# A change to a kernel

A Trainium2 kernel in raw Bass. Each change is traced through the code before it is run; then its result is given, and at the end why.

## The inputs

From the reference program:

~~~python
D_MODEL = 1024
BATCH = 1
SEQ = 256
DEPTH = 2
HEAD_DIM = 64
N_DIFF_HEADS = 4
DIFF_V_DIM = 2 * HEAD_DIM
DIFF_QK = N_DIFF_HEADS * 2 * HEAD_DIM
DIFF_WIDTH = N_DIFF_HEADS * DIFF_V_DIM
N_FOX_HEADS = 8
FOX_WIDTH = N_FOX_HEADS * HEAD_DIM
N_BUCKETS = 32
MAX_DISTANCE = 128
Q_BLOCK = 128
N_KEYS = 128
N_EXPERTS = N_KEYS * N_KEYS
PEER_HEADS = 8
PEER_TOPK = 16
PEER_QDIM = 256
PEER_HALF = PEER_QDIM // 2
TOKEN_BLOCK = 128
EPS = 1e-6
IN_SIZES = (DIFF_QK, DIFF_QK, DIFF_WIDTH, FOX_WIDTH, FOX_WIDTH, FOX_WIDTH, N_FOX_HEADS, D_MODEL, D_MODEL)
IN_WIDTH = sum(IN_SIZES)
N_META = 16
BLOCK = 128
MLA_HEADS = 4
Q_LORA = 256
KV_LORA = 256
QK_NOPE = 128
QK_ROPE = 64
QK_HEAD = QK_NOPE + QK_ROPE
V_HEAD = 128
MLA_WIDTH = MLA_HEADS * V_HEAD
RET_HEADS = 4
RET_HEAD = 128
RET_WIDTH = RET_HEADS * RET_HEAD
MIX_WIDTH = MLA_WIDTH + RET_WIDTH
IN_SIZES_2 = (Q_LORA, KV_LORA, QK_ROPE, RET_WIDTH, RET_WIDTH, RET_WIDTH, RET_WIDTH)
N_IN = sum(IN_SIZES_2)
ROPE_BASE = 10000.0
def setup_inputs(seed=0):
    out = dict(first_inputs(seed))
    for name, value in second_inputs(seed + 1).items():
        if name != "x":
            out[name + "_2"] = value
    return out
def setup_inputs(seed=0):
    import zlib
    import numpy as np
    out = dict(_drawn_inputs(seed))
    spreads = {}
    factors = {'norm2_g': 4.837,
     'q_a_norm_g_2': 6.656,
     'kv_a_norm_g_2': 2.85,
     'q_norm_g_2': 6.089,
     'k_norm_g_2': 6.881,
     'mla_out_norm_g_2': 3.222,
     'ret_norm_g_2': 5.749,
     'ret_norm_b_2': 5.63,
     'ffn_norm_g_2': 3.385}
    for name, (base, spread) in spreads.items():
        noise = np.random.default_rng([zlib.crc32(name.encode()), seed]).standard_normal(out[name].shape)
        drawn = base * np.exp(spread * noise) if base else spread * noise
        out[name] = __import__('jax').numpy.asarray(drawn.astype(out[name].dtype))
    for name, factor in factors.items():
        out[name] = (out[name] * factor).astype(out[name].dtype)
    return out
~~~

## The kernel

This version passes the check below. Parts that the changes do not touch are left out, as marked.

~~~python
import math
from contextlib import ExitStack
import numpy as np
import concourse.bass as bass
from concourse import mybir
ALU = mybir.AluOpType
ACT = mybir.ActivationFunctionType
AX = mybir.AxisListType
F32 = mybir.dt.float32
U32 = mybir.dt.uint32
P = 128
D = 1024
KC = D // P
SEQ = 256
META = 16
T2 = SEQ + META
# ... lines 17 to 36 left out
TILE = 4096
RING = 3
TILES1 = 18
# ... lines 40 to 47 left out
C1_N1, C1_N2, C1_SUB, C1_LAM, C1_BF, C1_LI, C1_FF, C1_KEY = 0, 8, 16, 17, 273, 274, 276, 340
NC1 = 596
C2_N1, C2_N2, C2_QA, C2_KVA, C2_QG, C2_KG, C2_MO, C2_RG, C2_RB, C2_KPE = 0, 8, 16, 18, 20, 22, 24, 28, 32, 36
NC2 = C2_KPE + KC * 64
K_ID, K_FLIP, K_MASK, K_IOTA, K_OH = 0, 128, 256, 512, 562
# ... lines 53 to 71 left out
def place1(n):
    if n in EARLY1:
        return RING + EARLY1.index(n)
    return n % RING if n < TILES1 else n % 2
# ... lines 76 to 152 left out
        at = units[1].index((1, f"dn{k}"))
# ... lines 154 to 161 left out
TILE_COLS2 = [TILE] * 5 + [3584] + [TILE] * 13 + [FC * P] * 8
# ... lines 163 to 170 left out
def last_order():
# ... lines 172 to 174 left out
    out, done, at = [], 0, 0.0
    for v, c in zip(beside, share):
        at += c
        while done < round(at / sum(share) * pieces):
            out.append("rows")
            done += 1
        out.append(v)
    for c in range(KC):
        if c < 2:
            out.append("rows")
        if c in EARLY:
            out.append(2)
        out.append(1)
    return out + [2] * (STEPS2 - len(EARLY)) + [3] * STEPS2
def program(nc, x_in, meta_in, ws, c1_in, c2_in, fin_g, rel, k1_in, k2_in, euv, out):
    with ExitStack() as ctx:
        def sem(name):
            return ctx.enter_context(nc.semaphore(name))
# ... lines 193 to 215 left out
        wring = sb("wring", [P, 2, TILE])
        xT = sb("xT", [P, KC, T2])
        fing = sb("fing", [P, KC])
        kst = sb("kst", [P, K_OH])
        ones = sb("ones", [P, 1])
        eps = sb("eps", [P, 4])
        ident = kst[:, K_ID:K_ID + P]
        flip = kst[:, K_FLIP:K_FLIP + P]
        mask = kst[:, K_MASK:K_MASK + 2 * P]
        iota = kst[:, K_IOTA:K_IOTA + CAND]
        zeros = eps[:, 2:3].to_broadcast([P, 512])
        with ExitStack() as first:
            sb = region(first, "first")
            cols = sb("cols", [P, NC1])
# ... lines 230 to 237 left out
            dqT, fqT, mgT = qm[:, 0:4, :], qm[:, 4:8, :], qm
            dkT, fkT = sb("dkT", [P, 4, SEQ]), sb("fkT", [P, 4, SEQ])
            dv, fv = sb("dv", [P, 2, 512]), sb("fv", [P, 2, 512])
            ydT, yfT = sb("ydT", [P, 4, P]), sb("yfT", [P, 4, P])
            logit_exp = sb("logit_exp", [P, 4, SEQ])
            nl, ex = logit_exp[:, 0:2, :], logit_exp[:, 2:4, :]
            foT = logit_exp[:, :, :].rearrange("p a n -> p (a n)").rearrange("p (c t) -> p c t", c=KC)
            raw = foT
            prob = sb("prob", [P, 4, SEQ])
            pr, pt = prob[:, 0:2, :], prob[:, 2:4, :]
            fox = prob[0:FH, :, :].rearrange("p a n -> p (a n)")[:, 0:5 * P].rearrange("p (a n) -> p a n", a=5)
            foxc = sb("foxc", [FH, SEQ])
# ... lines 250 to 262 left out
        vm, rvm = ([sb(f"{n}m_{l}", [META, 512]) for l in range(DEPTH)] for n in ("v", "rv"))
# ... lines 264 to 287 left out
        msoft = sb("msoft", [META, 3, MH * META])
        mcol = sb("mcol", [META, 4, MH])
        if used["first"] > used["second"]:
            sb("spare", [P, used["first"] - used["second"]])
        cosR, sinR = (k2st[:, c:c + T2] for c in (K2_CR, K2_SR))
        cosM, sinM = (k2st[0:64, c:c + T2] for c in (K2_CM, K2_SM))
        mask2 = k2st[:, K2_MASK:K2_MASK + T2]
# ... lines 295 to 313 left out
        with ExitStack() as late:
            sb = tensors(late)
            wlate = sb("wlate", [P, LATE, TILE])
# ... lines 317 to 319 left out
            nl1, ex1, pr1 = (sb(n, [P, 2, T2]) for n in ("nl1", "ex1", "pr1"))
# ... lines 321 to 324 left out
        ring = [wring[:, 0, :], wring[:, 1, :], w3] + early
# ... lines 326 to 331 left out
        A = {n: sem(n) for n in PER_TILE}
        B = {n: sem(n) for n in PER_UNIT}
        b_step, b_cols = sem("b_step"), sem("b_cols")
        a_step, a_lam, a_lexp, a_cols = sem("a_step"), sem("a_lam"), sem("a_lexp"), sem("a_cols")
        u_free, v_free = sem("u_free"), sem("v_free")
        gelu_done, gate_exp, e_acc = sem("gelu_done"), sem("gate_exp"), sem("e_acc")
        diag_done, e_step, e_gmax, e_idx, e_x = (sem(n) for n in (
            "diag_done", "e_step", "e_gmax", "e_idx", "e_x"))
        w_full = [sem(f"w_full{i}") for i in range(RING + len(EARLY1))]
# ... lines 341 to 346 stand in the diff
        def window_order(lead, attend, experts, layer2):
            for s in attend(0):
                yield
            e = experts()
            for k in range(lead * TURN):
                next(e)
                yield
# ... lines 354 to 372 left out
        def tokens_of(tt):
            return slice(META + tt * P, META + (tt + 1) * P)
        class Tile:
            def __init__(self, u):
                self.u, self.l, self.tt = u, u // 2, u % 2
            def at(self, name, k):
                return self.u * PER_TILE[name] + k
            def wait(self, eng, name, k):
                eng.wait_ge(A[name], self.at(name, k))
            def inc(self, ins, name):
                ins.then_inc(A[name], 1)
            def filled(self, eng, group):
                self.wait(eng, "a_pj", GA[group] + 1)
            def evacuated(self, eng, group):
                sem_, k = FREED[group]
                self.wait(eng, sem_, k)
            def bank(self, group):
                return PA[(self.u * NG + GA[group]) % 2]
        class Unit:
            def __init__(self, v):
# ... lines 393 to 396 left out
                self.main = slice(0, P) if self.t else slice(META, T0)
                self.x = slice(T0, T2) if self.t else slice(0, T0)
                self.xmain = tokens_of(self.t)
# ... lines 400 to 404 left out
            def wait(self, eng, name, k):
                eng.wait_ge(B[name], self.at(name, k))
            def inc(self, ins, name):
                ins.then_inc(B[name], 1)
                self.made[name] = self.made.get(name, 0) + 1
            def q(self, group):
                return PLACE2[self.v, group]
            def filled(self, eng, group):
                eng.wait_ge(A["a_pj"], UNITS * NG + self.q(group) + 1)
# ... lines 414 to 429 left out
        def layer2_slot(n):
            if n < DEPTH * TILES2:
                slot = place1(UNITS * TILES1 + n)
                return ring[slot], w_full[slot], 16 * loads1(slot, UNITS * TILES1 + n + 1)
# ... lines 434 to 437 left out
            slot = place1(UNITS * TILES1 + k - LATE)
            return ring[slot], w_full[slot], 16 * (loads1(slot, UNITS * TILES1 + DEPTH * TILES2) + turn)
        def layer2_taken(n):
            v, i = divmod(n, TILES2)
            return UNITS * NG + Unit(v).q(TILE_LAST2[v // DEPTH][i]) + 1
        scratch = nc.dram_tensor("bias_scratch", [DH, 384], F32, kind="Internal")
# ... lines 444 to 457 stand in the diff
            for n in range(2 * DEPTH * TILES2):
                m = n - DEPTH * TILES2
                if n < 2:
                    sp.wait_ge(A["a_pj"], (UNITS - 1) * NG + GA[LAST_GROUP[TILES1 - 2 + n]] + 1)
                elif m < 0:
                    sp.wait_ge(A["a_pj"], layer2_taken(n - 2))
                elif m < LATE:
                    sp.wait_ge(e_x, 2 * UNITS)
                else:
                    sp.wait_ge(A["a_pj"], layer2_taken(n - LATE - 2))
# ... lines 468 to 470 left out
                sp.dma_start(w[:, 0:c], ws[DEPTH * TILES1 + n // TILES2 % DEPTH * TILES2 + i, :, 0:c]).then_inc(full, 16)
            for t in range(2):
                for k in range(0, KC, KC // 2):
                    sp.wait_ge(B["b_x"], Unit(2 * t + 1).at("b_x", 4 + k + KC // 2))
                    sp.dma_start(out[:, k:k + KC // 2, t * P:(t + 1) * P], xT[:, k:k + KC // 2, tokens_of(t)]).then_inc(out_full, 16)
            sp.wait_ge(out_full, 64)
        @block.tensor
        def _(pe):
            def attend(u):
                T = Tile(u)
                l, tt = T.l, T.tt
                n = (tt + 1) * P
                kcol = cols[:, C1_KEY:C1_KEY + 256].rearrange("p (a n) -> p a n", a=2)
                wff = cols[:, C1_FF:C1_FF + KC * FH].rearrange("p (k n) -> p k n", k=KC)
                def weights(t, kcs):
                    i = u * TILES1 + t
                    pe.wait_ge(w_full[place1(i)], 16 * loads1(place1(i), i + 1))
                    return ring[place1(i)].rearrange("p (k n) -> p k n", k=kcs)
                def group(name):
                    q = u * NG + GA[name] - 2
                    if q >= 0:
                        name_, k = FREED[GROUPS_A[q % NG]]
                        pe.wait_ge(A[name_], q // NG * PER_TILE[name_] + k)
                    return T.bank(name)
                def column_sums(name, squares, after, summed):
# ... lines 496 to 501 left out
                    T.inc(m, "a_pj")
                def spread(name, at, k, r):
# ... lines 504 to 507 left out
                    T.inc(m, "a_pj")
                def features(name, w, c0, act, kcs, arriving=None):
                    b = group(name)
                    for c in range(4):
                        for k in range(kcs):
                            if c == 0 and arriving and k in arriving[1]:
                                T.wait(pe, arriving[0], arriving[1][k])
                            m = pe.matmul(b[:, c * P:(c + 1) * P], w[:, k, (c0 + c) * P:(c0 + c + 1) * P], act[:, k, :],
                                          start=k == 0, stop=k == kcs - 1)
                    T.inc(m, "a_pj")
                def tokens(name, w):
# ... lines 519 to 521 left out
                    T.inc(m, "a_pj")
                def scores(i):
                    fo = i >= 2 * DH
                    if i == 0:
                        T.evacuated(pe, "dk")
# ... lines 527 to 529 left out
                    if i == 2 * DH:
                        T.evacuated(pe, "fk")
# ... lines 532 to 535 left out
                    q, k = (fqT, fkT) if fo else (dqT, dkT)
# ... lines 537 to 551 left out
                def values(v):
                    if v == 0:
                        T.evacuated(pe, "fv")
                    T.wait(pe, "a_pt", v + 1)
                    if T.at("a_or", v) > 0:
                        T.wait(pe, "a_or", v)
                    x, c = (dv, v) if v < DH else (fv, (v - DH) // 2)
                    for t in range(tt + 1):
                        m = pe.matmul(O[:, 0:P], x[:, t, c * P:(c + 1) * P], pt[:, v % 2, t * P:(t + 1) * P],
                                      start=t == 0, stop=t == tt)
# ... lines 562 to 571 stand in the diff
                features("dk", weights(1, KC), 0, hA, KC, ("a_h", {k: k + 1 for k in range(KC)}))
                yield
                tokens("dv", weights(2, KC))
                yield
                features("fq", weights(3, KC), 0, hA, KC)
                yield
                features("fk", weights(4, KC), 0, hA, KC)
                b = group("ff")
                pe.wait_ge(a_cols, 16 * (l + 1))
                for k in range(KC):
                    m = pe.matmul(b[0:FH, 0:P], wff[:, k, :], hA[:, k, :], start=k == 0, stop=k == KC - 1)
                T.inc(m, "a_pj")
                yield
                tokens("fv", weights(5, KC))
# ... lines 586 to 592 left out
                for i in range(MAPS + 2):
                    if i < MAPS:
                        scores(i)
                        if i % 4 == 0:
                            w = weights(6 + i // 4, KC)
# ... lines 598 to 601 left out
                        if i % 4 == 3:
                            T.inc(m, "a_pj")
# ... lines 604 to 608 left out
                w = weights(10, 4)
                T.wait(pe, "a_or", DH + FH)
                features("fo0", w, 0, yfT, 4)
                column_sums("dst", [(sqA[:, h, :], h) for h in range(DH)], {0: 3}, False)
                yield
                features("fo1", w, 4, yfT, 4)
                spread("dbc", 10, DH, 2)
                yield
                w = weights(11, 4)
                features("do0", w, 0, ydT, 4, ("a_y", {0: 1}))
                features("do1", w, 4, ydT, 4)
                yield
                features("out0", weights(12, KC), 0, mgT, KC, ("a_y", {0: 2, 4: 3}))
                yield
                features("out1", weights(13, KC), 0, mgT, KC)
                yield
                def queries(t, arriving=None):
                    features(f"wq{t}", weights(14 + t, KC), 0, raw, KC, arriving)
                def key_scores(t):
# ... lines 628 to 632 left out
                    T.inc(m, "a_pj")
                queries(0, ("a_xr", {0: 3, 4: 4}))
# ... lines 635 to 639 left out
                for hf in range(2):
                    b = group(f"hn{hf}")
                    for c in range(4):
                        m = pe.transpose(b[:, c * P:(c + 1) * P], raw[:, 4 * hf + c, :], ident)
                    T.inc(m, "a_pj")
# ... lines 645 to 654 left out
            def experts():
                for q in range(UNITS * GROUPS_TILE):
# ... lines 657 to 665 left out
                    if g == 0 and PE_ROWS[q]:
                        if u:
                            pe.wait_ge(e_x, 2 * u)
# ... lines 669 to 687 left out
            def layer2(v):
# ... lines 689 to 692 left out
                def weights(i, kcs, width=TILE):
                    w, full, n = layer2_slot(v * TILES2 + i)
                    pe.wait_ge(full, n)
                    return w[:, 0:width].rearrange("p (k n) -> p k n", k=kcs)
                def group(name):
                    q = U.q(name) - RING2
                    if q >= 0:
                        w, before = ORDER2[q]
                        Unit(w).evacuated(pe, before)
                    elif q == -RING2:
                        Tile(UNITS - 1).evacuated(pe, GROUPS_A[NG - 1])
                    elif q == 2 - RING2:
                        pe.wait_ge(e_x, 2 * (UNITS - 1))
                    return U.bank(name)
                def done(m):
                    m.then_inc(A["a_pj"], 1)
# ... lines 709 to 721 left out
                def key_spread(b, at):
                    for i in range(2):
                        if not t:
                            pe.matmul(b[:, i * T:i * T + META], stb[:, at + 4 + i:at + 5 + i].to_broadcast([P, P]), ident[:, 0:META],
# ... lines 726 to 737 left out
                def features(name, w, cs, act, kcs, m=P, arriving=None):
                    b = group(name)
                    for i, c in enumerate(cs):
                        for k in range(kcs):
                            if i == 0 and arriving and k in arriving[1]:
                                U.wait(pe, arriving[0], arriving[1][k])
                            x = pe.matmul(b[0:m, i * T:(i + 1) * T], w[:, k, c:c + m], act[:, k, 0:T], start=k == 0,
                                          stop=k == kcs - 1)
                    done(x)
# ... lines 747 to 765 left out
                def meta_scores():
# ... lines 767 to 769 left out
                    for h in range(MH):
                        o = b[0:META, h * META:(h + 1) * META]
                        pe.matmul(o, qn[:, h, 0:META], kn[:, h, 0:META], start=True, stop=False)
                        m = pe.matmul(o, qr[:, h, 0:META], kr[:, h, 0:META], start=False, stop=True)
# ... lines 774 to 907 left out
                features("kpe", cols2[:, C2_KPE:C2_KPE + KC * 64].rearrange("p (k n) -> p k n", k=KC), (0,), hB, KC, 64)
                yield
                w = weights(1, 1, 3584)
# ... lines 911 to 913 left out
                features("qnA", wq, (0, P), cq, 2)
                features("qnB", wq, (2 * P, 3 * P), cq, 2)
# ... lines 916 to 925 left out
                features("qrA", wq, (512, 576), cq, 2, 64)
                features("qrB", wq, (640, 704), cq, 2, 64)
                yield
                features("knA", wkv, (0, P), cq[:, 2:4, :], 2)
                features("knB", wkv, (2 * P, 3 * P), cq[:, 2:4, :], 2)
                yield
                tokens("v", wkv, 512, cq[:, 2:4, :], 2, main, P)
                if not t:
                    tokens("vm", wkv, 512, cq[:, 2:4, :], 2, slice(0, META), META)
                w = weights(2, KC)
# ... lines 936 to 954 left out
                if v == DEPTH:
                    pe.wait_ge(e_x, 2 * UNITS)
# ... lines 957 to 963 left out
                w = weights(3, KC)
                features("rkA", w, (0, P), hB, KC)
# ... lines 966 to 971 left out
                features("rkB", w, (2 * P, 3 * P), hB, KC)
# ... lines 973 to 975 left out
                w = weights(4, KC)
# ... lines 977 to 980 left out
                if not t:
                    tokens("rvm", w, 0, hB, KC, slice(0, META), META)
                w = weights(5, KC)
                features("rgA", w, (0, P), hB, KC)
# ... lines 985 to 994 left out
                features("rgB", w, (2 * P, 3 * P), hB, KC)
# ... lines 996 to 1014 left out
                w = weights(6, KC)
# ... lines 1016 to 1033 left out
                if not t:
                    features("outA", w, (0, P), yT, KC, P, ("b_y", {k: k + 1 for k in range(KC)}))
                    features("outB", w, (2 * P, 3 * P), yT, KC)
                yield
                w = weights(7, KC)
                features("outC", w, (0, P), yT, KC)
                features("outD", w, (2 * P, 3 * P), yT, KC)
                yield
                raw = "b_xr", {k: k + 1 for k in range(KC)}
                w = weights(8, KC)
                features("g0", w, (0, P), xr, KC, P, raw)
                column_sums("st2", both(hB, None), 2)
                yield
                features("u0", w, (2 * P, 3 * P), xr, KC)
# ... lines 1048 to 1050 left out
                for j in range(1, FC // 2):
                    w = weights(8 + j, KC)
                    features(f"g{j}", w, (0, P), hB, KC, P, ("b_h", {k: KC + k + 1 for k in range(KC)}) if j == 1 else None)
                    features(f"u{j}", w, (2 * P, 3 * P), hB, KC)
                    yield
                for c in range(KC):
                    w = weights(8 + FC // 2 + c, FC, FC * P)
                    first = ("b_act", {k: k // 2 + 1 for k in range(FC)}) if c == 0 else None
                    features(f"dn{c}", w, (0,), actT, FC, P, first)
# ... lines 1060 to 1067 left out
        def _(act):
            def attend(u):
                T = Tile(u)
                l, tt = T.l, T.tt
                n = (tt + 1) * P
                tx, own = tokens_of(tt), slice(tt * P, (tt + 1) * P)
                def out(name, dst, scale=1.0):
                    T.filled(act, name)
                    src = T.bank(name)[:]
                    if len(dst.shape) == 3:
                        src = src.rearrange("p (a n) -> p a n", a=dst.shape[1])
                    T.inc(act.activation(dst, src, ACT.Copy, scale=scale), "a_evac")
                def square(hf):
                    T.inc(act.activation(sqA[:, 4 * hf:4 * hf + 4, :], xT[:, 4 * hf:4 * hf + 4, tx], ACT.Square), "a_sq")
                def deviation(name):
                    T.filled(act, name)
                    b = T.bank(name)
                    act.activation(st[:, 1:2], b[:, 0:1], ACT.Identity, scale=1.0 / D, bias=eps[:, 0:1])
                    T.inc(act.activation(st[:, 0:1], b[:, 0:1], ACT.Sqrt, scale=1.0 / D, bias=eps[:, 0:1]), "a_evac")
                def exps(i):
# ... lines 1088 to 1090 left out
                    T.inc(act.activation(ex[:, i % 2, 0:n], nl[:, i % 2, 0:n], ACT.Exp, scale=-1.0,
# ... lines 1092 to 1099 left out
                    if v < DH:
                        i = act.activation(ydT[:, v, :], O[:, 0:P], ACT.Copy)
                    else:
                        r = slice(64 * (v % 2), 64 * (v % 2) + 64)
                        i = act.activation(yfT[r, (v - DH) // 2, :], O[r, 0:P], ACT.Copy)
                    T.inc(i, "a_or")
                if u == 0:
# ... lines 1107 to 1120 stand in the diff
                yield
                out("dv", dv[:, tt, :])
                yield
                out("fq", fqT, scale=0.125)
                yield
                out("fk", fkT[:, :, own])
                T.filled(act, "ff")
                T.inc(act.activation(fox[:, 0, :], T.bank("ff")[0:FH, 0:P], ACT.Identity, bias=cols[0:FH, C1_BF:C1_BF + 1]),
# ... lines 1129 to 1133 left out
                T.inc(act.activation(fox[:, 3, :], fox[:, 2, :], ACT.Exp, scale=-1.0), "a_misc")
# ... lines 1135 to 1139 left out
                for i in range(MAPS + 2):
                    if i < MAPS:
                        exps(i)
                        if i % 4 == 3:
                            name = f"gate{i // 4}"
                            T.filled(act, name)
                            T.inc(act.activation(gate[:, i - 3:i + 1, :].rearrange("p c t -> p (c t)"), T.bank(name)[:],
                                                 ACT.Tanh, scale=0.5), "a_evac")
# ... lines 1148 to 1155 left out
                T.inc(act.activation(st[:, 6:6 + DH], first_columns(T.bank("dst"), 0, DH, P), ACT.Sqrt, scale=1.0 / P, bias=eps[:, 0:1]),
# ... lines 1157 to 1164 left out
                def key_scores(t):
                    if u:
                        act.wait_ge(e_idx, PAIRS * (u - 1) + t + 2)
                    out(f"s{t}", keys[:, t, :], scale=st[:, 5:6])
                for hf in range(2):
                    T.wait(act, "a_x", hf + 1)
                    square(hf)
# ... lines 1172 to 1180 left out
                for hf in range(2):
                    out(f"hn{hf}", h2n[:, u % 2, hf * 512:(hf + 1) * 512], scale=st[:, 5:6])
# ... lines 1183 to 1193 left out
                if u == 1:
                    act.dma_start(cols[:, 0:NC1], c1_in[1, :, :]).then_inc(a_cols, 16)
# ... lines 1196 to 1215 left out
            def layer2(v):
# ... lines 1217 to 1220 left out
                n = T2 if t else T0
# ... lines 1222 to 1226 left out
                def copy(name, dst, src, scale=1.0):
                    U.inc(act.activation(dst, src, ACT.Copy, scale=scale), "b_evac")
                def deviation(name, k, first=False):
                    U.filled(act, name)
                    b = U.bank(name)
                    if first:
                        U.inc(act.activation(stb[:, 16:17], b[:, k * P:k * P + 1], ACT.Identity, scale=EPS / D, bias=eps[:, 3:4]), "b_m")
                        U.wait(act, "b_m", 1)
                        act.activation(stb[:, 155:156], b[:, 0:1], ACT.Identity, scale=1.0 / D, bias=stb[:, 16:17])
                        act.activation(stb[:, 152:153], b[:, 0:1], ACT.Sqrt, scale=1.0 / D, bias=stb[:, 16:17])
                    r = slice(1, k + 1) if first else slice(0, k)
                    act.activation(stb[:, 155 + r.start:155 + r.stop], first_columns(b, r.start, r.stop, P), ACT.Identity, scale=1.0 / D, bias=eps[:, 0:1])
                    U.inc(act.activation(stb[:, 152 + r.start:152 + r.stop], first_columns(b, r.start, r.stop, P), ACT.Sqrt, scale=1.0 / D, bias=eps[:, 0:1]),
                          "b_evac")
                def exps(h):
# ... lines 1242 to 1244 left out
                    U.inc(act.activation(ex[:, h % 2, 0:n], nl[:, h % 2, 0:n], ACT.Exp, scale=stb[:, 40 + h:41 + h],
# ... lines 1246 to 1257 left out
                def silu_gate(p):
                    name = f"rg{'AB'[p]}"
                    U.wait(act, "b_rg", p + 1)
                    U.inc(act.activation(sil[:, 2 * p:2 * p + 2, 0:T], (rot1 if t else rot0)[:, :, 0:T], ACT.Tanh, scale=0.5), "b_rt")
                if l == 0:
                    act.wait_ge(e_x, 2 * (3 + t))
# ... lines 1264 to 1267 left out
                for i in range(4):
                    if l:
                        Unit(v - 1).wait(act, "b_x", 4 + 2 * i + 2)
                    square(sqx[:, 2 * i:2 * i + 2, 0:T], xT[:, 2 * i:2 * i + 2, U.x])
                if l == 0:
                    for i in range(KC):
                        m = act.activation((sq2_1 if t else sq2_0)[:, i, :], xT[:, i, U.xmain], ACT.Square, scale=fing[:, i:i + 1])
                        if i % 2:
                            U.inc(m, "b_sq")
                deviation("st1", c, l == 0)
                yield
                for p in range(2):
# ... lines 1280 to 1285 left out
                    act.activation(cq[:, 2 * p, 0:T], b[:, 0, :], ACT.Copy, scale=col((C2_QA, C2_KVA)[p]))
                    copy(name, cq[:, 2 * p + 1, 0:T], b[:, 1, :], scale=col((C2_QA, C2_KVA)[p] + 1))
# ... lines 1288 to 1294 left out
                for p in range(2):
# ... lines 1296 to 1298 left out
                    copy(name, qn[:, 2 * p:2 * p + 2, 0:T], two(U.bank(name)), scale=gq[:, 0:1])
# ... lines 1300 to 1303 left out
                for s in range(c):
                    act.activation(stb[:, 18 + s:19 + s], b[:, (c + s) * P:(c + s) * P + 1], ACT.Sqrt, scale=1.0 / 256, bias=stb[:, 172 + s:173 + s])
                    m = act.activation(stb[:, 16 + s:17 + s], b[:, s * P:s * P + 1], ACT.Identity, scale=EPS / 256, bias=stb[:, 174 + s:175 + s])
                U.inc(m, "b_evac")
                for p in range(2):
# ... lines 1309 to 1311 left out
                    copy(name, qr[:, 2 * p:2 * p + 2, 0:T], two(U.bank(name), 64), scale=gq[0:64, 1:2])
# ... lines 1313 to 1321 left out
                copy("v", v1[:] if t else v0[l][:], U.bank("v")[:], scale=stb[:, 20:21])
                if not t:
                    U.filled(act, "vm")
                    copy("vm", vm[l][:], U.bank("vm")[0:META, :], scale=stb[0:META, 21:22])
# ... lines 1326 to 1328 left out
                for s in range(c):
                    act.activation(stb[:, 24 + 4 * s:28 + 4 * s], first_columns(b, 4 * s, 4 * s + 4, wide(9 * c)), ACT.Sqrt, scale=1.0 / QKH,
# ... lines 1331 to 1333 left out
                U.inc(act.activation(stb[:, 66:66 + 4 * c], stb[:, 58:58 + 4 * c], ACT.Sqrt, scale=1.0 / QKH, bias=eps[:, 0:1]),
# ... lines 1335 to 1342 left out
                if not t:
                    U.wait(act, "b_t", 1)
                    U.inc(act.activation(msoft[:, 0, :], PT[0:META, 0:MH * META], ACT.Copy), "b_pt")
# ... lines 1346 to 1371 left out
                U.inc(act.activation(stb[:, 90:90 + 4 * c], first_columns(U.bank("sm"), 0, 4 * c, wide(4 * c)), ACT.Sqrt, scale=1.0 / P, bias=eps[:, 0:1]),
# ... lines 1373 to 1377 left out
                for s in range(c):
                    m = act.activation(stb[:, 106 + 4 * s:110 + 4 * s], first_columns(U.bank("sr"), 4 * s, 4 * s + 4, wide(4 * c)), ACT.Sqrt, scale=1.0 / P,
# ... lines 1380 to 1383 left out
                for i in range(4):
                    U.wait(act, "b_x", i + 1)
                    square(hB[:, 2 * i:2 * i + 2, 0:T], xT[:, 2 * i:2 * i + 2, U.x])
# ... lines 1387 to 1394 left out
                U.inc(act.activation(gt[:, 0, :, 0:T], gs[:, :, 0:T], ACT.Tanh, scale=0.5), "b_gt")
                yield
                for j in range(1, FC // 2):
# ... lines 1398 to 1400 left out
                    U.inc(act.activation(gt[:, j % 2, :, 0:T], two(U.bank(f"g{j}")), ACT.Tanh, scale=0.5), "b_gt")
                    if j == 1 and v < 2 * DEPTH - 1:
                        U.wait(act, "b_h", 2 * KC)
                        act.dma_start(cols2[:, 0:NC2], c2_in[UNITS2[v + 1][1], :, :]).then_inc(b_cols, 16)
                    yield
                for i in range(KC):
                    yield
# ... lines 1408 to 1414 stand in the diff
                pass
        @block.vector
        def _(dve):
            tt_ = dve.tensor_tensor
            stt = dve.scalar_tensor_tensor
            settled = {"a": 0, "b": 0, "e": 0}
            def step(ins):
# ... lines 1422 to 1430 left out
            def attend(u):
                T = Tile(u)
                l, tt = T.l, T.tt
                n = (tt + 1) * P
                tx, own = tokens_of(tt), slice(tt * P, (tt + 1) * P)
                keyed = slice(P, 2 * P) if tt == 0 else slice(0, 2 * P)
                flat = lambda v: v.rearrange("p c t -> p (c t)")
                def root(group):
                    T.evacuated(dve, group)
                    step(dve.reciprocal(st[:, 2:3], st[:, 0:1]))
                    settle()
                    step(stt(st[:, 3:4], st[:, 1:2], -0.5, st[:, 2:3], ALU.mult, ALU.mult))
                    settle()
                    step(tt_(st[:, 4:5], st[:, 3:4], st[:, 2:3], ALU.mult))
                    settle()
                    T.inc(stt(st[:, 5:6], st[:, 4:5], 1.5, st[:, 2:3], ALU.add, ALU.mult), "a_r")
                def norm(group, gain):
                    T.filled(dve, group)
                    for c in range(KC):
                        T.inc(stt(hA[:, c, :], xT[:, c, tx], cols[:, gain + c:gain + c + 1], T.bank(group)[:, 0:P],
                                  ALU.mult, ALU.mult), "a_h")
                def gained(gain, hf):
                    gains = cols[:, gain + 4 * hf:gain + 4 * hf + 4].unsqueeze(2).to_broadcast([P, 4, P])
                    T.inc(tt_(raw[:, 4 * hf:4 * hf + 4, :], xT[:, 4 * hf:4 * hf + 4, tx], gains, ALU.mult), "a_xr")
                def logits(i):
# ... lines 1456 to 1459 left out
                    T.inc(dve.tensor_tensor_reduce(out=nl[:, i % 2, 0:n], in0=S[i % 2][:, 0:n], in1=b, scale=-1.0,
                                                   scalar=BIG, op0=ALU.add, op1=ALU.min,
                                                   accum_out=nmax[:, i % 2, 0:1]), "a_sr")
                def probs(i):
# ... lines 1464 to 1467 left out
                    if i < 2 * DH and i % 2:
                        step(dve.tensor_scalar(erec[:, p, 0:1], erec[:, p, 0:1], lam[:, 5:6], None, ALU.mult))
                        settle()
                        m = stt(pr[:, v % 2, 0:n], ex[:, p, 0:n], erec[:, p, 0:1], pr[:, v % 2, 0:n], ALU.mult, ALU.add)
                    else:
                        if v >= 2:
# ... lines 1474 to 1479 stand in the diff
                        o = C1_LAM + 128 * a
                        m = dve.tensor_tensor_reduce(out=junk[:, 64 * a:64 * a + 64], in0=cols[:, o:o + 64],
# ... lines 1482 to 1496 stand in the diff
                T.evacuated(dve, "dq")
                T.inc(tt_(dqT, dqT, T.bank("bc1")[:, 0:P].unsqueeze(1).to_broadcast([P, 4, P]), ALU.mult), "a_h")
                yield
                yield
                yield
                yield
# ... lines 1503 to 1506 left out
                if tt == 0:
# ... lines 1508 to 1510 left out
                    tt_(lam[:, 5:6], lam[:, 4:5], cols[:, C1_LI:C1_LI + 1], ALU.subtract)
                    step(tt_(lam[:, 6:7], cols[:, C1_SUB:C1_SUB + 1], cols[:, C1_LI + 1:C1_LI + 2], ALU.mult))
                T.wait(dve, "a_misc", 2)
                step(tt_(fox[:, 4, :], fox[:, 1, :], fox[:, 4, :], ALU.subtract))
                settle()
                T.inc(dve.tensor_tensor_scan(foxc[:, own], eps[0:FH, 1:2].to_broadcast([FH, P]), fox[:, 4, :],
# ... lines 1517 to 1523 stand in the diff
                        f = S[h // 2][:, 256 * (h % 2):256 * (h % 2) + 256]
                        m = tt_(bias[:, h, :], f, mask, ALU.add)
                    m.then_inc(setup_dve, 1)
                    dve.wait_ge(setup_dve, 1)
                yield
                for i in range(MAPS + 2):
# ... lines 1530 to 1545 left out
                for hf in range(2):
                    c = slice(4 * hf, 4 * hf + 4)
                    T.filled(dve, f"do{hf}")
                    T.inc(stt(flat(mgT[:, c, :]), flat(gate[:, c, :]), 1.0, T.bank(f"do{hf}")[:], ALU.add, ALU.mult), "a_do")
                    T.wait(dve, "a_do", hf + 1)
                    T.inc(tt_(mgT[:, c, :], mgT[:, c, :], foT[:, c, :], ALU.add), "a_y")
                yield
                for hf in range(2):
                    x = xT[:, 4 * hf:4 * hf + 4, tx]
                    T.filled(dve, f"out{hf}")
                    T.inc(stt(x, T.bank(f"out{hf}")[:].rearrange("p (c t) -> p c t", c=4), 0.5, x, ALU.mult, ALU.add), "a_x")
                    T.wait(dve, "a_x", hf + 1)
                    gained(C1_N2, hf)
                    yield
                yield
                root("st2")
# ... lines 1562 to 1588 left out
            def best_keys(k, h0=0, h1=2):
                u, t = divmod(k, PAIRS)
                Tile(u).evacuated(dve, f"s{t}")
# ... lines 1592 to 1640 left out
            def expert_sum(u):
                dve.wait_ge(v_free, pe_rows((u + 1) * GROUPS_TILE) + u + 1)
                for hf in range(2):
                    x = xT[:, 4 * hf:4 * hf + 4, tokens_of(u % 2)]
                    total = (S if u == UNITS - 1 else EA)[hf]
                    tt_(x, x, total[:].rearrange("p (c t) -> p c t", c=4), ALU.add).then_inc(e_x, 1)
            def sum_rows(q, first, last):
                for i in range(PE_ROWS[q], GB)[first:last]:
# ... lines 1649 to 1652 left out
                    if n == summed_rows(q // GROUPS_TILE * GROUPS_TILE):
                        if q:
                            dve.wait_ge(e_x, 2 * (q // GROUPS_TILE))
# ... lines 1656 to 1659 left out
            def experts():
                for q in range(TURNS_E * GROUPS):
                    k, g = divmod(q, GROUPS)
                    u = k // PAIRS
                    if q % GROUPS_TILE == 0:
                        Tile(u).evacuated(dve, "hn1")
# ... lines 1666 to 1669 left out
                    for i in range(GB):
# ... lines 1671 to 1673 left out
                        dve.tensor_tensor_reduce(out=r, in0=r, in1=h2n[:, u % 2, :],
                                                 scale=1.0, scalar=0.0, op0=ALU.mult, op1=ALU.add,
# ... lines 1676 to 1710 left out
            def layer2(v):
# ... lines 1712 to 1715 left out
                n = T2 if t else T0
# ... lines 1717 to 1725 left out
                def root(group, k):
                    U.evacuated(dve, group)
                    r, m, a, b = (stb[:, i:i + k] for i in (158, 155, 161, 164))
                    bstep(dve.reciprocal(r, stb[:, 152:152 + k]))
                    bsettle()
                    bstep(stt(a, m, -0.5, r, ALU.mult, ALU.mult))
                    bsettle()
                    bstep(tt_(b, a, r, ALU.mult))
                    if group == "st1":
                        dve.tensor_scalar(stb[:, 172:172 + c], m[:, 0:c], EPS, None, ALU.mult)
                        bstep(dve.tensor_scalar(stb[:, 174:174 + c], m[:, 0:c], EPS * EPS, None, ALU.mult))
                    bsettle()
                    U.inc(stt(stb[:, 167:167 + k], b, 1.5, r, ALU.add, ALU.mult), "b_r")
# ... lines 1739 to 1741 left out
                def gained(W, i):
                    W.inc(dve.tensor_scalar(hB[:, i, 0:T], xT[:, i, U.x], col(C2_N1 + i), None, ALU.mult), "b_h")
# ... lines 1744 to 1837 left out
                if l == 0:
                    dve.wait_ge(b_cols, 16 * (v + 1))
                    dve.wait_ge(e_x, 2 * (3 + t))
# ... lines 1841 to 1925 left out
                if not t:
                    centered("rvm", rvm[l][:], META, 2)
# ... lines 1928 to 1962 left out
                for i in range(4):
                    name = f"out{'ABCD'[i]}"
                    U.filled(dve, name)
                    x = xT[:, 2 * i:2 * i + 2, U.x]
                    U.inc(tt_(x, x, two(U.bank(name)), ALU.add), "b_x")
                    U.wait(dve, "b_x", i + 1)
                    for k in (2 * i, 2 * i + 1):
                        U.inc(dve.tensor_scalar(xr[:, k, 0:T], xT[:, k, U.x], col(C2_N2 + k), None, ALU.mult), "b_xr")
# ... lines 1971 to 1979 left out
                root("st2", c)
# ... lines 1981 to 2006 left out
                for i in range(KC):
                    U.filled(dve, f"dn{i}")
                    x = xT[:, i, U.x]
                    U.inc(stt(x, U.bank(f"dn{i}")[:, 0:T], 0.5, x, ALU.mult, ALU.add), "b_x")
                    if l == 0 and i:
# ... lines 2012 to 2014 left out
                        gained(Unit(v + 1), i - 1)
                        if i == KC - 1:
                            U.wait(dve, "b_x", 4 + KC)
                            gained(Unit(v + 1), i)
# ... lines 2019 to 2029 left out
        def _(pool):
# ... lines 2031 to 2037 left out
            for n in range(UNITS * SLOTS):
# ... lines 2039 to 2045 left out
                if ROWS <= n < ROWS + MORE:
                    pool.wait_ge(A["a_pj"], GA[LAST_GROUP[EARLY1[0] - 1]] + 1)
                elif ROWS - 2 * len(EARLY1) <= n < ROWS:
                    tile = EARLY1[(n - ROWS) // 2 + len(EARLY1)]
                    pool.wait_ge(A["a_pj"], GA[LAST_GROUP[tile]] + 1)
# ... lines 2051 to 2056 left out
def chunks(w, n):
    k = w.shape[0] // P
    return w.reshape(k, P, w.shape[1] // n, n).transpose(2, 1, 0, 3).reshape(w.shape[1] // n, P, k * n)
def padded(t):
    out = np.zeros(t.shape[:-1] + (TILE,), t.dtype)
    out[..., :t.shape[-1]] = t
    return out
def column(v, rows=P):
    return v.reshape(-1, rows).T
def layout_stream(a):
    tiles = []
    for l in range(DEPTH):
# ... lines 2069 to 2075 stand in the diff
        tiles.append(chunks(a["w_out"][l], 512))
        tiles.append(chunks(a["w_query"][l], 512))
    for l in range(DEPTH):
        w = a["w_in_2"][l]
        tiles.append(chunks(w[:, 0:512], 512))
        tiles.append(chunks(w[:, 576:2624], 512))
        q = a["w_q_b_2"][l].reshape(256, MH, QKH)
        q = np.concatenate([q[:, :, :P].reshape(256, -1), q[:, :, P:].reshape(256, -1)], axis=1)
        kv = a["w_kv_b_2"][l].reshape(256, MH, 2 * P)
        kv = np.concatenate([kv[:, :, :P].reshape(256, -1), kv[:, :, P:].reshape(256, -1)], axis=1)
        tiles.append(padded(np.concatenate([chunks(q, 768), chunks(kv, 1024)], axis=2)))
        tiles.append(chunks(a["w_out_2"][l], 512))
        gu = a["w_gate_up_2"][l].reshape(D, 2, DFF // 256, 256).transpose(0, 2, 1, 3).reshape(D, 2 * DFF)
        tiles.append(chunks(gu, 512))
        tiles.append(padded(chunks(a["w_down_2"][l], P)))
    return np.concatenate(tiles, axis=0)
def layout_cols1(a):
    out = np.zeros((DEPTH, P, NC1), np.float32)
    for l in range(DEPTH):
        o = out[l]
        o[:, C1_N1:C1_N1 + 8] = column(a["norm1_g"][l])
        o[:, C1_N2:C1_N2 + 8] = column(a["norm2_g"][l])
        o[:, C1_SUB] = a["diff_subln_g"][l]
        o[:, C1_LAM:C1_LAM + 256] = a["diff_lambda"][l].reshape(1, 256)
# ... lines 2100 to 2103 left out
        o[:, C1_FF:C1_FF + 64] = a["w_in"][l][:, 3072:3080].reshape(KC, P, FH).transpose(1, 0, 2).reshape(P, 64)
        o[:, C1_KEY:C1_KEY + 256] = a["sub_keys"][l].transpose(2, 0, 1).reshape(P, 256)
    return out
def layout_cols2(a):
    out = np.zeros((DEPTH, P, NC2), np.float32)
    for l in range(DEPTH):
        o = out[l]
        for at, name in ((C2_N1, "attn_norm_g_2"), (C2_N2, "ffn_norm_g_2"), (C2_QA, "q_a_norm_g_2"),
                         (C2_KVA, "kv_a_norm_g_2"), (C2_MO, "mla_out_norm_g_2"), (C2_RG, "ret_norm_g_2"),
                         (C2_RB, "ret_norm_b_2")):
            c = column(a[name][l])
            o[:, at:at + c.shape[1]] = c
        for at, name in ((C2_QG, "q_norm_g_2"), (C2_KG, "k_norm_g_2")):
            o[:, at] = a[name][l][:P]
            o[:64, at + 1] = a[name][l][P:]
        o[:, C2_KPE:] = a["w_in_2"][l][:, 512:576].reshape(KC, P, 64).transpose(1, 0, 2).reshape(P, KC * 64)
    return out
def constants1():
# ... lines 2122 to 2134 left out
    k[:BUCKETS, K_OH:K_OH + 384] = bucket[None, :] == np.arange(BUCKETS)[:, None]
    return k
def constants2():
    k = np.zeros((P, NK2), np.float32)
    p = np.arange(P)
    for h in range(RH):
        lg = math.log(1.0 - 2.0 ** (-5.0 - h))
        diff = np.arange(T2)[None, :] - p[:, None]
        k[:, K2_D + T2 * h:K2_D + T2 * (h + 1)] = np.where(diff >= 0, np.exp(np.maximum(diff, 0) * lg), 0.0) * P ** -0.5
    pos = np.arange(T2, dtype=np.float32)
    for dim, c, s in ((128, K2_CR, K2_SR), (64, K2_CM, K2_SM)):
        inv = (np.float32(10000.0) ** (-np.arange(0, dim, 2, dtype=np.float32) / dim)).astype(np.float32)
        ang = (pos[None, :] * inv[:, None]).astype(np.float32)
        k[:dim, c:c + T2] = np.concatenate([np.cos(ang), np.cos(ang)])
        k[:dim, s:s + T2] = np.concatenate([np.sin(ang), -np.sin(ang)])
    k[:, K2_MASK:K2_MASK + T2] = np.where((T0 + p)[:, None] >= np.arange(T2)[None, :], 0.0, NEG)
    return k
def kernel(**inputs):
    import concourse.bacc as bacc
# ... lines 2154 to 2160 stand in the diff
        "cols2": layout_cols2(a),
        "final_g": column(a["final_norm_g"]),
        "rel_bias": a["rel_bias"],
        "const1": constants1(),
        "const2": constants2(),
        "experts": np.concatenate([a["expert_u"], a["expert_v"]], axis=2),
    }
    nc = bacc.Bacc("TRN2", target_bir_lowering=False, num_devices=1, dynamic_dma_scratch_size=4096)
    arrays, args = {}, []
    for name, v in feed.items():
        v = np.ascontiguousarray(v)
        arrays[f"in_{name}"] = v
        args.append(nc.dram_tensor(f"in_{name}", v.shape, mybir.dt.from_np(v.dtype), kind="ExternalInput").ap())
    args.append(nc.dram_tensor("out_x", (P, KC, SEQ), F32, kind="ExternalOutput").ap())
# ... lines 2175 to 2177 left out
    return np.ascontiguousarray(got.transpose(2, 1, 0).reshape(1, SEQ, D))
~~~

## The check

Each version is built for the chip and then run in the instruction-level simulator with its race detector on. The run must end, and the outputs must be finite and agree with the reference within bounds. A version can fail by a data race, a semaphore race, a deadlock, NaN or inf, wrong values, a read of memory that it has not written, or a refusal by the build. The simulator fills memory that was never written with NaN and refuses most reads of bytes that still belong to an earlier tile. The race detector takes semaphore waits and drains, with what follows from them, as order. Queue order serves between TensorE's matmuls and transposes, except in the row-tile case below; on another engine it does not order a compute instruction's write after an earlier compute instruction's read, whatever the distance. It also counts as data races, when nothing orders them, two engines on one PSUM bank and 32-partition quadrant, reads included; two matmuls from different row tiles of one tiling mode into one bank and quadrant; and two Pool instructions in which different Q7 cores both read or both write the same 16 partitions, the cores being counted from each operand's start partition. A wait on an engine's compute instruction covers its earlier compute instructions. Most reads of SBUF or PSUM bytes last written under another tensor's name are refused, padding included.

## Change 1, to the kernel above

~~~diff
--- before.py
+++ after.py
@@ -341,6 +341,7 @@
         late_full = [sem(f"late_full{i}") for i in range(LATE)]
         row_full = [sem(f"row_full{i}") for i in range(ROWS + MORE)]
         x_full, const_full, meta_full, const2_full = (sem(n) for n in ("x_full", "const_full", "meta_full", "const2_full"))
+        gain_full, first_full, kst_full = sem("gain_full"), sem("first_full"), sem("kst_full")
         memset_done, setup_dve = sem("memset_done"), sem("setup_dve")
         setup_pe, setup_act = sem("setup_pe"), sem("setup_act")
         scratch_out, scratch_in, out_full = sem("scratch_out"), sem("scratch_in"), sem("out_full")
@@ -444,14 +445,20 @@
         block = ctx.enter_context(nc.Block())
         @block.sync
         def _(sp):
-            sp.dma_start(xT[:, :, META:T2], x_in).then_inc(x_full, 16)
-            sp.dma_start(cols[:, 0:NC1], c1_in[0, :, :]).then_inc(a_cols, 16)
+            sp.dma_start(xT[:, :, tokens_of(0)], x_in[:, 0, :, :]).then_inc(x_full, 16)
+            sp.dma_start(cols[:, 0:C1_LAM], c1_in[0, :, 0:C1_LAM]).then_inc(gain_full, 16)
+            sp.dma_start(ring[0][:, 0:TILE // 2], ws[0, :, 0:TILE // 2]).then_inc(first_full, 16)
             for n in range(UNITS * TILES1):
                 if before1(n) is not None:
                     u, t = divmod(before1(n), TILES1)
                     sp.wait_ge(A["a_pj"], u * NG + GA[LAST_GROUP[t]] + 1)
-                sp.dma_start(ring[place1(n)], ws[n // (2 * TILES1) * TILES1 + n % TILES1, :, :])\
+                at = 0 if n else TILE // 2
+                sp.dma_start(ring[place1(n)][:, at:TILE], ws[n // (2 * TILES1) * TILES1 + n % TILES1, :, at:TILE])\
                   .then_inc(w_full[place1(n)], 16)
+                if n == 0:
+                    sp.dma_start(cols[:, C1_LAM:NC1], c1_in[0, :, C1_LAM:NC1]).then_inc(a_cols, 16)
+                if n == 1:
+                    sp.dma_start(xT[:, :, tokens_of(1)], x_in[:, 1, :, :]).then_inc(x_full, 16)
                 if n == 8:
                     sp.dma_start(xT[:, :, 0:META], meta_in).then_inc(meta_full, 16)
                     sp.dma_start(fing[:], fin_g).then_inc(meta_full, 16)
@@ -562,10 +569,25 @@
                     T.inc(m, "a_o")
                 column_sums("st1", [(sqA[:, c, :], 0) for c in range(KC)], {0: 1, 4: 2}, True)
                 yield
+                b = group("dq")
                 if u == 0:
-                    pe.wait_ge(const_full, 48)
+                    pe.wait_ge(first_full, 16)
+                    w = ring[0].rearrange("p (a k n) -> p a k n", a=2, k=KC)
+                else:
+                    w = weights(0, 2 * KC).rearrange("p (a k) n -> p a k n", a=2)
+                for c in range(4):
+                    if u == 0 and c == 2:
+                        weights(0, 2 * KC)
+                    for k in range(KC):
+                        if c == 0 and k % 4 == 0:
+                            T.wait(pe, "a_xr", 1 + k // 4)
+                        m = pe.matmul(b[:, c * P:(c + 1) * P], w[:, c // 2, k, c % 2 * P:(c % 2 + 1) * P], raw[:, k, :],
+                                      start=k == 0, stop=k == KC - 1)
+                T.inc(m, "a_pj")
+                if u == 0:
+                    pe.wait_ge(const_full, 32)
                     pe.matmul(PT[0:DH, 0:384], relb[:], onehot, start=True, stop=True).then_inc(setup_pe, 1)
-                features("dq", weights(0, KC), 0, raw, KC, ("a_xr", {0: 1, 4: 2}))
+                    pe.wait_ge(kst_full, 16)
                 yield
                 spread("bc1", 5, 1, 1)
                 yield
@@ -1107,14 +1129,18 @@
                     act.wait_ge(x_full, 16)
                 if u >= 2:
                     act.wait_ge(e_x, 2 * (u - 1))
+                if u == 1:
+                    act.wait_ge(x_full, 32)
                 square(0)
                 square(1)
+                if u == 0:
+                    act.dma_start(kst[:], k1_in[:, 0:K_OH]).then_inc(kst_full, 16)
                 deviation("st1")
+                yield
+                out("dq", dqT, scale=0.125)
                 if u == 0:
                     act.wait_ge(setup_pe, 1)
                     act.activation(gvec, PT[0:DH, 0:384], ACT.Copy).then_inc(setup_act, 1)
-                yield
-                out("dq", dqT, scale=0.125)
                 yield
                 yield
                 out("dk", dkT[:, :, own])
@@ -1408,7 +1434,6 @@
                 U.check(["b_evac", "b_m", "b_bc", "b_sq", "b_sk", "b_e", "b_pt", "b_or", "b_rt", "b_gt", "b_me"])
             act.dma_start(onehot, k1_in[0:BUCKETS, K_OH:NK1]).then_inc(const_full, 16)
             act.dma_start(relb[:], rel).then_inc(const_full, 16)
-            act.dma_start(kst[:], k1_in[:, 0:K_OH]).then_inc(const_full, 16)
             act.wait_ge(memset_done, 1)
             act.activation(st[:, 15:16], eps[:, 0:1], ACT.Sqrt)
             for _ in window_order(1, attend, experts, layer2):
@@ -1474,6 +1499,19 @@
                             T.wait(dve, "a_t", v - 1)
                         m = dve.tensor_scalar(pr[:, v % 2, 0:n], ex[:, p, 0:n], erec[:, p, 0:1], None, ALU.mult)
                     T.inc(m, "a_p")
+                if u == 0:
+                    dve.wait_ge(gain_full, 16)
+                    dve.wait_ge(x_full, 16)
+                else:
+                    if u == 1:
+                        dve.wait_ge(x_full, 32)
+                    dve.wait_ge(a_cols, 16 * (l + 1))
+                    Tile(u - 1).filled(dve, "wq3")
+                if u >= 2:
+                    dve.wait_ge(e_x, 2 * (u - 1))
+                for hf in range(2):
+                    gained(C1_N1, hf)
+                root("st1")
                 if tt == 0:
                     dve.wait_ge(a_cols, 16 * (l + 1))
                     for a in range(2):
@@ -1482,15 +1520,6 @@
                                                      in1=cols[:, o + 64:o + 128], scale=1.0, scalar=0.0, op0=ALU.mult,
                                                      op1=ALU.add, accum_out=lam[:, a:a + 1])
                     m.then_inc(a_lam, 1)
-                if u == 0:
-                    dve.wait_ge(x_full, 16)
-                else:
-                    Tile(u - 1).filled(dve, "wq3")
-                if u >= 2:
-                    dve.wait_ge(e_x, 2 * (u - 1))
-                for hf in range(2):
-                    gained(C1_N1, hf)
-                root("st1")
                 yield
                 yield
                 norm("bc1", C1_N1)
@@ -1517,7 +1546,7 @@
                                              foxc[:, P - 1:P] if tt else 0.0, ALU.mult, ALU.add), "a_c")
                 yield
                 if u == 0:
-                    dve.wait_ge(const_full, 48)
+                    dve.wait_ge(kst_full, 16)
                     dve.tensor_scalar(nsel[:], kst[0:FH, K_ID:K_ID + FH], -1.0, None, ALU.mult)
                     dve.wait_ge(setup_pe, 2)
                     for h in range(DH):
@@ -2069,7 +2098,8 @@
         w = a["w_in"][l]
         cut = np.cumsum([512, 512, 512, 512, 512, 512, FH])
         dq, dk, dv_, fq, fk, fv_, ff, gates_ = np.split(w, cut, axis=1)
-        for x in (dq, dk, dv_, fq, fk, fv_, gates_):
+        tiles.append(chunks(dq, 256).transpose(1, 0, 2).reshape(1, P, TILE))
+        for x in (dk, dv_, fq, fk, fv_, gates_):
             tiles.append(chunks(x, 512))
         tiles.append(chunks(a["w_fox_o"][l], 1024))
         tiles.append(chunks(a["w_diff_o"][l], 1024))
@@ -2154,7 +2184,7 @@
     from concourse.bass_utils import run_bass_kernel_spmd
     a = {k: np.asarray(v) for k, v in inputs.items()}
     feed = {
-        "x": a["x"][0].T.reshape(KC, P, SEQ).transpose(1, 0, 2),
+        "x": a["x"][0].T.reshape(KC, P, 2, P).transpose(1, 2, 0, 3),
         "meta": a["meta_tokens_2"].T.reshape(KC, P, META).transpose(1, 0, 2),
         "weights": layout_stream(a),
         "cols1": layout_cols1(a),
~~~

### Trace

1. Hunks in order.
- Three semaphores are added: `gain_full`, `first_full`, `kst_full`.
- Sync queue: the x load splits into two halves, both on `x_full`. The `cols` load splits at `C1_LAM` = 17 (`gain_full`, `a_cols`). The first weight tile splits at column 2048 (`first_full`, `w_full[0]`).
- TensorE: `features("dq", ...)` becomes an inline loop with a two-block weight view. The setup matmul into `PT` moves after it; `const_full` is now awaited at 32, and `kst_full` at 16.
- ScalarE: unit 1 waits `x_full` 32. The `kst` DMA moves after the squares of unit 0, and the `gvec` copy after `out("dq")`. The earlier `kst` DMA on `const_full` goes.
- VectorE: `gained` and `root("st1")` move before the lambda products; there are new waits on `gain_full`, `x_full` and `a_cols`. `nsel` waits on `kst_full`.
- Host: the dq tile is laid out as two 256-column blocks, and x as (P, 2, KC, P).

2. Host x layout. `a["x"][0].T` is 1024 x 256. After `reshape(KC, P, 2, P).transpose(1, 2, 0, 3)` it is (128, 2, 8, 128), with element [p, t, k, j] = x of token 128t+j, feature 128k+p. `x_in[:, 0, :, :]` is (128, 8, 128). The destination `xT[:, :, tokens_of(0)]` covers columns 16 to 143 and has the same shape; `tokens_of(1)` covers 144 to 271. The values are the same as before.

3. dq layout. `chunks(dq, 256)` is (2, 128, 2048), and after transpose and reshape it is (1, 128, 4096) with inner order a, k, n of 2, 8, 256. The unit 0 view is `"p (a k n) -> p a k n"` with a=2, k=8, so n=256. The later units' view comes from `weights(0, 2 * KC)`, which is (128, 16, 256), split as (2, 8). For c=3 the loop reads block 1, columns 128 to 255: dq columns 384 to 511. This agrees with the output columns `b[:, 384:512]`. c=0 and c=1 read only block 0, which is bytes of the first half.

4. Does TensorE read the second half of slot 0 before it lands? At c=2 `weights(0, 2 * KC)` waits on `w_full[0]`; one load of that slot gives 16, provided place 0 is `n % RING` = 0, as the `ring[0]` in the new code assumes. For n=0 `at` is 2048; for every later n it is 0, so whole tiles load. The first half has its own semaphore, so the two halves of the tile do not share a count. Reload of slot 0 waits on the `a_pj` of a group issued after both waits.

5. `group("dq")` is called once, before the loop, and `T.inc(m, "a_pj")` fires once, so the counts stay as they were. The `a_xr` waits are 1 at k=0 and 2 at k=4, and `gained` increments it once per half. These hold.

6. Does the reordering deadlock? TensorE: st1 sums, dq, wait `const_full` 32, setup matmul, wait `kst_full` 16, yield. ScalarE: squares, `kst` DMA, deviation, yield, `out("dq")`, wait `setup_pe`. The two `const_full` DMAs are issued before ScalarE's window begins, and `kst` before anything ScalarE could block on from TensorE. The number of yields in ScalarE's stream is unchanged. VectorE's `root("st1")` waits only for the deviation, and its later `a_cols` wait depends on a DMA that sync issues after n=0. No cycle shows.

7. `const_full` at 32 is the total of its two remaining DMAs, so either order of landing meets it only when both are complete. `kst_full` and `gain_full` have one DMA each. `kst` readers on TensorE follow the wait after dq; the printed VectorE reader waits `kst_full`. Whether `column_sums` reads `kst` earlier stands in left-out lines.

8. `cols`: columns 0 to 16 come under `gain_full`, which VectorE awaits before `gained(C1_N1, ...)`. Columns 17 to 595 come under `a_cols`. VectorE awaits it before the lambda products; TensorE awaits 16 before the `wff` matmul, and ScalarE's `C1_BF` read waits for that group through `T.filled(act, "ff")`. The full reload comes in unit 1 on ScalarE and brings `a_cols` to 32, long after the first 16 was awaited. This closes.

9. Now `x_full`. Previously one DMA raised it. Now sync issues
`sp.dma_start(xT[:, :, tokens_of(0)], x_in[:, 0, :, :]).then_inc(x_full, 16)`
and, in the same queue at n == 1,
`sp.dma_start(xT[:, :, tokens_of(1)], x_in[:, 1, :, :]).then_inc(x_full, 16)`.
Unit 0 waits for 16 on ScalarE (`act.wait_ge(x_full, 16)`) and on VectorE (`dve.wait_ge(x_full, 16)`). Can increments of the second DMA meet these waits?

10. What stands between the two issues: the gain DMA, the half tile, the rest of tile 0, the `cols` remainder and tile 1. The only sync wait in that stretch is under `if before1(n) is not None`. The body of `before1` is left out, but tiles 0 and 1 are the first loads of places 0 and 1, and nothing has yet used those places. A wait there would be on `a_pj`, which only TensorE work raises. That work needs unit 0's squares, and tile 0 itself. So no wait on x precedes the second issue, and both DMAs can be in flight together.

11. Does the queue order the completions? The Trainium skill's DMA page says a DMA's 16 increments come from engines that finish independently, that completion is not FIFO per issuing engine, and that two DMAs in flight on one semaphore let a wait for the earlier one pass on the later one's increments. With 15 increments of the first half and one of the second, the count is 16 while part of columns 16 to 143 has not landed. Five transfers in between make this unlikely in time, but none is ordered by a wait. Thus 16 is an intermediate value that different increments can meet. `square(0)` would then read `xT` bytes whose write is unproved. The 32 waits of unit 1 are the full total and are sound.

12. The contrast is visible in the same diff: every other split transfer has a semaphore of its own or is awaited at its total. Only `x_full` is awaited part-way.

13. Remaining places. The `PT` bank: the setup matmul runs after dq, and ScalarE copies it after `setup_pe`, which orders the copy behind the matmul. The moved lambda products write `junk` and `lam`, and the printed `lam` reads come later; any other users of `junk` would stand in left-out lines. The operands of the new matmuls are SBUF with a PSUM output, as before.

14. Weighing: layout, counts and order of the moved work hold on the printed lines. The fault met first is the wait at 16 on `x_full` with two unordered DMAs outstanding. It is structural, in every schedule, though wrong data would appear only in some. The forecast is that the race detector reports a semaphore race on `x_full`; a report as a data race on `xT` is the nearest alternative.

Verdict before the run: it fails with a semaphore race (chance of passing: 17 in 100).

### Result

The version failed with a semaphore race.

~~~text
SemaphoreRace: Activation (I-10755) waits for semaphore $199 x_full >= 16, which can be met by SP (I-52) (incremented it to 16) and also by SP (I-58) (incremented it to 32): on hardware the wait may pass after either.
~~~

## Trying a fix

Step 11 found this: SP I-52 and I-58 are the two x loads, both counted on `x_full`, and Activation I-10755 is the wait at 16 they can both meet. VectorE also has a wait at 16. The second half needs its own semaphore.

~~~diff
--- before.py
+++ after.py
@@ -343,4 +343,5 @@
         x_full, const_full, meta_full, const2_full = (sem(n) for n in ("x_full", "const_full", "meta_full", "const2_full"))
         gain_full, first_full, kst_full = sem("gain_full"), sem("first_full"), sem("kst_full")
+        x1_full = sem("x1_full")
         memset_done, setup_dve = sem("memset_done"), sem("setup_dve")
         setup_pe, setup_act = sem("setup_pe"), sem("setup_act")
@@ -459,5 +460,5 @@
                     sp.dma_start(cols[:, C1_LAM:NC1], c1_in[0, :, C1_LAM:NC1]).then_inc(a_cols, 16)
                 if n == 1:
-                    sp.dma_start(xT[:, :, tokens_of(1)], x_in[:, 1, :, :]).then_inc(x_full, 16)
+                    sp.dma_start(xT[:, :, tokens_of(1)], x_in[:, 1, :, :]).then_inc(x1_full, 16)
                 if n == 8:
                     sp.dma_start(xT[:, :, 0:META], meta_in).then_inc(meta_full, 16)
@@ -1131,5 +1132,5 @@
                     act.wait_ge(e_x, 2 * (u - 1))
                 if u == 1:
-                    act.wait_ge(x_full, 32)
+                    act.wait_ge(x1_full, 16)
                 square(0)
                 square(1)
@@ -1505,5 +1506,5 @@
                 else:
                     if u == 1:
-                        dve.wait_ge(x_full, 32)
+                        dve.wait_ge(x1_full, 16)
                     dve.wait_ge(a_cols, 16 * (l + 1))
                     Tile(u - 1).filled(dve, "wq3")
~~~

`x_full` and `x1_full` now have one DMA each, so every wait at 16 on either is the full total, and unit 1 still waits for its half on both engines. The cost is one more semaphore. The first report may have hidden another fault: the moved setup matmul and `gvec` copy, and the split `cols` and `kst` loads, touch memory whose other users stand partly in left-out lines. That is the main doubt. Chance of passing: 80 in 100.

The patched version passed the check.

The run bears out the cause: with the second half of x on `x1_full`, the semaphore race is gone and no other fault shows, though the patched version was not run on a chip. The patch cures the fault. It adds no wait, keeps both x loads in flight together and costs one semaphore. The forecast's doubt about left-out users of the moved work brought no report. The printed lines show no other place to mend.

## Why change 1 failed

The deciding rule stands in the Trainium skill's DMA page: up to 16 engines finish independently, so two DMAs in flight on one semaphore can fill a count before the first has landed. The same page reports stale reads on trn2 from this pattern, so `square(0)` could read columns not yet landed. Before the change one DMA loaded all of x, so 16 was the total.

The trace in hindsight. The forecast was right. Steps 9 to 11 decided it, and they hold. The five transfers counted in step 11 recount correctly: gains, half tile, rest of tile 0, `cols` remainder, tile 1.

Step 12 is false: "Only `x_full` is awaited part-way." `a_cols` is also awaited at 16 and later reaches 32; its second load is issued only in unit 1, as step 8 notes.

Steps 4 and 10 leaned on the left-out `EARLY1`, `loads1` and `before1`, step 7 on left-out `column_sums` lines, step 13 on whether `junk` has other users. The patched version, which changes only how the second half of x is signalled and awaited, settles these doubts for the simulator.

To carry over. When one DMA is split into several, check whether any wait is for less than the semaphore's total while another DMA on that semaphore can be in flight; queue order between the issues does not help.
